# A change to a kernel

A Trainium2 kernel in raw Bass. Each change is traced through the code before it is run; then its result is given, and at the end why.

## The reference

~~~python
import math
import jax, jax.numpy as jnp
from jax import lax
import numpy as np
D_MODEL = 1024
BATCH = 1
SEQ = 256
DEPTH = 2
CHUNK = 64
N_MIXERS = 2
D_FF = 2816
PLE_DIM = 256
S5_GROUP = 16
S5_GROUPS = D_MODEL // S5_GROUP
S5_STATE = 64
SB_HEAD_DIM = 64
SB_HEADS = D_MODEL // SB_HEAD_DIM
Q_BLOCK = 128
N_A = (DEPTH + 1) // 2
N_B = DEPTH // 2
EPS = 1e-6
DT_MIN = 1e-3
DT_MAX = 1e-1
kernel_name = 'hybrid_s5_stickbreaking_macaron'
def rmsnorm(x, g):
    xf = x.astype(jnp.float32)
    y = xf * lax.rsqrt(jnp.mean(xf * xf, axis=-1, keepdims=True) + EPS)
    return (y * g.astype(jnp.float32)).astype(x.dtype)
def swiglu(x, w1, w3, w2):
    return (jax.nn.silu(x @ w1) * (x @ w3)) @ w2
def _cmul(ar, ai, br, bi):
    return ar * br - ai * bi, ar * bi + ai * br
def _s5_combine(e1, e2):
    a1r, a1i, b1r, b1i = e1
    a2r, a2i, b2r, b2i = e2
    ar, ai = _cmul(a2r, a2i, a1r, a1i)
    cr, ci = _cmul(a2r, a2i, b1r, b1i)
    return ar, ai, cr + b2r, ci + b2i
def s5_mixer(h, w_in, a_re, a_im, log_dt, b_re, b_im, c_re, c_im, d_skip, w_glu):
    bsz, seq_len, _ = h.shape
    f32 = jnp.float32
    u = h @ w_in
    ug = u.astype(f32).reshape(bsz, seq_len, S5_GROUPS, S5_GROUP)
    lam_re = jnp.minimum(a_re.astype(f32), -1e-4)
    lam_im = a_im.astype(f32)
    dt = jnp.exp(log_dt.astype(f32))[:, None]
    mag = jnp.exp(lam_re * dt)
    abar_re = mag * jnp.cos(lam_im * dt)
    abar_im = mag * jnp.sin(lam_im * dt)
    den = lam_re * lam_re + lam_im * lam_im
    nr = abar_re - 1.0
    ni = abar_im
    fr = (nr * lam_re + ni * lam_im) / den
    fi = (ni * lam_re - nr * lam_im) / den
    bre = b_re.astype(f32)
    bim = b_im.astype(f32)
    bbar_re = fr[..., None] * bre - fi[..., None] * bim
    bbar_im = fr[..., None] * bim + fi[..., None] * bre
    bu_re = jnp.einsum('blgh,gph->blgp', ug, bbar_re)
    bu_im = jnp.einsum('blgh,gph->blgp', ug, bbar_im)
    a_seq_re = jnp.broadcast_to(abar_re, (1, seq_len, S5_GROUPS, S5_STATE))
    a_seq_im = jnp.broadcast_to(abar_im, (1, seq_len, S5_GROUPS, S5_STATE))
    _, _, s_re, s_im = lax.associative_scan(
        _s5_combine, (a_seq_re, a_seq_im, bu_re, bu_im), axis=1)
    y = (jnp.einsum('blgp,ghp->blgh', s_re, c_re.astype(f32))
         - jnp.einsum('blgp,ghp->blgh', s_im, c_im.astype(f32)))
    y = y.reshape(bsz, seq_len, D_MODEL) + d_skip.astype(f32) * u.astype(f32)
    z = jax.nn.gelu(y).astype(h.dtype)
    z_out, z_gate = jnp.split(z @ w_glu, 2, axis=-1)
    return z_out * jax.nn.sigmoid(z_gate)
def stick_breaking_mixer(h, w_qkv, w_o):
    bsz, seq_len, _ = h.shape
    qkv = (h @ w_qkv).reshape(bsz, seq_len, 3, SB_HEADS, SB_HEAD_DIM)
    q = qkv[:, :, 0].transpose(0, 2, 1, 3)
    k = qkv[:, :, 1].transpose(0, 2, 1, 3)
    v = qkv[:, :, 2].transpose(0, 2, 1, 3)
    scale = SB_HEAD_DIM ** -0.5
    outs = []
    for blk in range(seq_len // Q_BLOCK):
        start = blk * Q_BLOCK
        end = start + Q_BLOCK
        qb = q[:, :, start:end]
        kb = k[:, :, :end]
        vb = v[:, :, :end]
        z = jnp.einsum('bhqd,bhkd->bhqk', qb, kb).astype(jnp.float32) * scale
        t_pos = start + jnp.arange(Q_BLOCK)[:, None]
        s_pos = jnp.arange(end)[None, :]
        strict = s_pos < t_pos
        log_keep = jnp.where(strict, jax.nn.log_sigmoid(-z), 0.0)
        later = lax.cumsum(log_keep, axis=3, reverse=True) - log_keep
        att = jnp.where(strict, jnp.exp(jax.nn.log_sigmoid(z) + later), 0.0)
        outs.append(jnp.einsum('bhqk,bhkd->bhqd', att.astype(vb.dtype), vb))
    o = jnp.concatenate(outs, axis=2).transpose(0, 2, 1, 3).reshape(bsz, seq_len, D_MODEL)
    return o @ w_o
def setup_inputs(seed: int = 0) -> dict:
    key = jax.random.key(seed)
    ks = jax.random.split(key, 32)
    f32 = jnp.float32
    nrm = lambda k, shape, s: jax.random.normal(k, shape, f32) * s
    gain = lambda k, shape: 1.0 + 0.02 * jax.random.normal(k, shape, f32)
    d_in = D_MODEL ** -0.5
    a_im0 = math.pi * jnp.arange(S5_STATE, dtype=f32)
    return {
        'x': jax.random.normal(ks[0], (BATCH, SEQ, D_MODEL), f32),
        'p': jax.random.normal(ks[1], (DEPTH, BATCH, SEQ, PLE_DIM), f32),
        'ffn1_norm': gain(ks[2], (DEPTH, D_MODEL)),
        'ffn1_w1': nrm(ks[3], (DEPTH, D_MODEL, D_FF), d_in),
        'ffn1_w3': nrm(ks[4], (DEPTH, D_MODEL, D_FF), d_in),
        'ffn1_w2': nrm(ks[5], (DEPTH, D_FF, D_MODEL), D_FF ** -0.5),
        'mix_norm': gain(ks[6], (DEPTH, D_MODEL)),
        'ffn2_norm': gain(ks[7], (DEPTH, D_MODEL)),
        'ffn2_w1': nrm(ks[8], (DEPTH, D_MODEL, D_FF), d_in),
        'ffn2_w3': nrm(ks[9], (DEPTH, D_MODEL, D_FF), d_in),
        'ffn2_w2': nrm(ks[10], (DEPTH, D_FF, D_MODEL), D_FF ** -0.5),
        'ple_norm': gain(ks[11], (DEPTH, D_MODEL)),
        'ple_proj': nrm(ks[12], (DEPTH, PLE_DIM, D_MODEL), PLE_DIM ** -0.5),
        'ple_gate': nrm(ks[13], (DEPTH, D_MODEL, D_MODEL), d_in),
        's5_w_in': nrm(ks[14], (N_A, D_MODEL, D_MODEL), d_in),
        's5_a_re': -0.5 + 0.01 * jax.random.normal(ks[15], (N_A, S5_GROUPS, S5_STATE), f32),
        's5_a_im': a_im0 + 0.01 * jax.random.normal(ks[16], (N_A, S5_GROUPS, S5_STATE), f32),
        's5_log_dt': jax.random.uniform(ks[17], (N_A, S5_GROUPS), f32,
                                        math.log(DT_MIN), math.log(DT_MAX)),
        's5_b_re': nrm(ks[18], (N_A, S5_GROUPS, S5_STATE, S5_GROUP), (2 * S5_GROUP) ** -0.5),
        's5_b_im': nrm(ks[19], (N_A, S5_GROUPS, S5_STATE, S5_GROUP), (2 * S5_GROUP) ** -0.5),
        's5_c_re': nrm(ks[20], (N_A, S5_GROUPS, S5_GROUP, S5_STATE), S5_STATE ** -0.5),
        's5_c_im': nrm(ks[21], (N_A, S5_GROUPS, S5_GROUP, S5_STATE), S5_STATE ** -0.5),
        's5_d': jax.random.normal(ks[22], (N_A, D_MODEL), f32),
        's5_w_glu': nrm(ks[23], (N_A, D_MODEL, 2 * D_MODEL), d_in),
        'sb_w_qkv': nrm(ks[24], (N_B, D_MODEL, 3 * D_MODEL), d_in),
        'sb_w_o': nrm(ks[25], (N_B, D_MODEL, D_MODEL), d_in),
        'final_norm': gain(ks[26], (D_MODEL,)),
    }
def reference(x, p, ffn1_norm, ffn1_w1, ffn1_w3, ffn1_w2, mix_norm, ffn2_norm,
              ffn2_w1, ffn2_w3, ffn2_w2, ple_norm, ple_proj, ple_gate,
              s5_w_in, s5_a_re, s5_a_im, s5_log_dt, s5_b_re, s5_b_im,
              s5_c_re, s5_c_im, s5_d, s5_w_glu, sb_w_qkv, sb_w_o, final_norm):
    h = x
    for i in range(DEPTH):
        h = h + 0.5 * swiglu(rmsnorm(h, ffn1_norm[i]), ffn1_w1[i], ffn1_w3[i], ffn1_w2[i])
        hn = rmsnorm(h, mix_norm[i])
        j = i // N_MIXERS
        if i % N_MIXERS == 0:
            m = s5_mixer(hn, s5_w_in[j], s5_a_re[j], s5_a_im[j], s5_log_dt[j],
                         s5_b_re[j], s5_b_im[j], s5_c_re[j], s5_c_im[j],
                         s5_d[j], s5_w_glu[j])
        else:
            m = stick_breaking_mixer(hn, sb_w_qkv[j], sb_w_o[j])
        h = h + m
        h = h + 0.5 * swiglu(rmsnorm(h, ffn2_norm[i]), ffn2_w1[i], ffn2_w3[i], ffn2_w2[i])
        gate = jax.nn.sigmoid(rmsnorm(h, ple_norm[i]) @ ple_gate[i])
        h = h + (p[i].astype(h.dtype) @ ple_proj[i]) * gate
    return rmsnorm(h, final_norm)
_drawn_inputs = setup_inputs
def setup_inputs(seed=0):
    import zlib
    import numpy as np
    out = dict(_drawn_inputs(seed))
    spreads = {}
    factors = {'ffn1_norm': 5.244,
     'mix_norm': 12.838,
     'ffn2_norm': 6.251,
     'ple_norm': 64.0,
     's5_a_re': 64.0,
     's5_b_re': 3.119,
     's5_b_im': 3.188,
     's5_c_re': 3.149,
     's5_c_im': 3.158,
     'final_norm': 7.837}
    for name, (base, spread) in spreads.items():
        noise = np.random.default_rng([zlib.crc32(name.encode()), seed]).standard_normal(out[name].shape)
        drawn = base * np.exp(spread * noise) if base else spread * noise
        out[name] = __import__('jax').numpy.asarray(drawn.astype(out[name].dtype))
    for name, factor in factors.items():
        out[name] = (out[name] * factor).astype(out[name].dtype)
    return out
~~~

## The kernel

This version passes the check below. Parts that the changes do not touch are left out, as marked.

~~~python
from contextlib import ExitStack
import concourse.bass as bass
from concourse import mybir
F32 = mybir.dt.float32
F32R = mybir.dt.float32r
BF16 = mybir.dt.bfloat16
ALU = mybir.AluOpType
ACT = mybir.ActivationFunctionType
P = 128
EPS = 1e-6
HALF = [0, 0, 1, 0, 1, 0, 1, 0, 1, 0]
TURN = 6.28125, 0.0019354820251464844, -1.7484556e-07
# ... lines 13 to 17 left out
        self.n0 = first_chunk
        self.u = operand
        self.f = ffn
        self.e = gates
        self.q = ples
CHUNKS = {"ffn1": 66, "ffn2": 66, "s5": 24, "attn": 32, "ple": 10, "final": 0}
SETS = {"ffn1": 1, "ffn2": 1, "s5": 2, "attn": 2, "ple": 1, "final": 0}
KINDS = [("ffn1", 0), ("s5", 0), ("ffn2", 0), ("ple", 0), ("ffn1", 1), ("attn", 1), ("ffn2", 1), ("ple", 1), ("final", 1)]
FFN_IN_TWO = 68
def plan(kinds):
    stages, n, u, f, e, q = [], 0, 0, 0, 0, 0
    for index, (kind, layer) in enumerate(kinds):
        stages.append(Stage(kind, layer, index, n, u, f, e, q))
        e, q = e + 4 * (kind in ("s5", "ple")), q + (kind == "ple")
        n, u, f = n + CHUNKS[kind], u + SETS[kind], f + (kind[:3] == "ffn")
        if kind[:3] == "ffn" and index:
            n += FFN_IN_TWO - CHUNKS[kind]
    return stages, n
def hybrid_trunk(nc, x, p, ffn1_norm, ffn1_w1, ffn1_w3, ffn1_w2, mix_norm, ffn2_norm, ffn2_w1, ffn2_w3, ffn2_w2,
                 ple_norm, ple_proj, ple_gate, s5_w_in, s5_a_re, s5_a_im, s5_log_dt, s5_b_re, s5_b_im,
                 s5_c_re, s5_c_im, s5_d, s5_w_glu, sb_w_qkv, sb_w_o, final_norm, out, kinds=KINDS):
    _, T, D = x.shape
    DFF = ffn1_w1.shape[2]
    KD = D // P
    TB = T // P
    NG = DFF // 256
    NB = KD // 2
    RING = 3
# ... lines 46 to 52 stand in the diff
    QG = 8
    STEPS = NH + 2
    DEPTH = 3
    norms = [ffn1_norm, mix_norm, ffn2_norm, ple_norm]
    norm_of = {"ffn1": 0, "s5": 1, "attn": 1, "ffn2": 2, "ple": 3}
    ffn_weights = {"ffn1": (ffn1_w1, ffn1_w3, ffn1_w2), "ffn2": (ffn2_w1, ffn2_w3, ffn2_w2)}
    with ExitStack() as ctx:
        top = [-(-nc.sbuf_base // 32) * 32]
        spot = {}
        def sb(name, shape, dt=F32, at=None):
            size = 2 if dt == BF16 else 4
            for d in shape[1:]:
                size *= d
            if at is None:
                at = top[0]
                top[0] += -(-size // 32) * 32
            spot[name] = at
            return nc.alloc_sbuf_tensor_at(name, shape, dt, offset=at)
        def sem(name):
            return ctx.enter_context(nc.semaphore(name))
        raw = sb("raw", [P, RING, 1024])
        w_hi = sb("w_hi", [P, RING, 1024], F32R)
        w_lo = sb("w_lo", [P, RING, 1024], F32R)
        xT = sb("xT", [P, KD, T])
        op_both = sb("op_both", [P, 2, KD, 2, T], F32R)
        op_hi, op_lo = op_both[:, :, :, 0, :], op_both[:, :, :, 1, :]
        squares = sb("squares", [P, 2, 2, T])
        square_sum = sb("square_sum", [P, 2, T])
        mean_sq = sb("mean_sq", [P, TB])
        r_col = sb("r_col", [P, TB])
        minus_half = sb("minus_half", [P, TB])
        r_diag = sb("r_diag", [P, TB, P])
        r_row = sb("r_row", [P, T])
        gain_rows = sb("gain_rows", [9 * KD, P])
        gain = sb("gain", [P, 9 * KD])
        a_n = sb("a_n", [P, 2, T])
        b_n = sb("b_n", [P, 2, T])
        silu = sb("silu", [P, 2, T])
        prod = sb("prod", [P, 2, T])
        g_hi = sb("g_hi", [P, 2, 2, T], F32R)
        g_lo = sb("g_lo", [P, 2, 2, T], F32R)
        rows_in = sb("rows_in", [P, TB, D], at=spot["g_hi"])
        p_rows = sb("p_rows", [P, TB, T])
        s5_rows = sb("s5_rows", [NQ, 4, P])
        skip = sb("skip", [P, NQ // 4, 2 * H], at=spot["p_rows"])
        p_hi = sb("p_hi", [P, 2, T], F32R)
# ... lines 99 to 106 stand in the diff
        zeros_b = sb("zeros_b", [P, P], BF16)
        half_1 = spot["op_both"] + 2 * KD * T * 4, spot["op_both"] + 3 * KD * T * 4
        mixer = top[0]
        w_in_state = sb("w_in_state", [P, 2, NQ, TAU, 2, H])
        w_state_out = sb("w_state_out", [P, 2, NQ, TAU + 1, 2, H])
        z_ops = sb("z_ops", [P, 2, NB, 4, T], F32R, at=spot["w_in_state"])
        turn_cos = sb("turn_cos", [P, NQ, NC])
        turn_sin = sb("turn_sin", [P, NQ, NC])
        decay = sb("decay", [P, NQ, NC])
        dense = sb("dense", [P, 2, 2, NQ * H], at=spot["turn_cos"])
        within = [sb(f"within{i}", [P, NQ // 2, P], at=half_1[1 - i]) for i in range(2)]
        x_scaled = sb("x_scaled", [P, KD, T], at=half_1[0])
        u_steps = sb("u_steps", [P, NQ, NC], at=spot["g_hi"])
        b_in = sb("b_in", [P, 2, NQ, H], at=half_1[0])
        c_in = sb("c_in", [P, 2, NQ, H], at=half_1[0] + 2 * NQ * H * 4)
        c_rows = sb("c_rows", [P, KD, 2, S], at=half_1[1])
        tmp = sb("tmp", [P, 2, NQ * 32], at=spot["decay"])
        small = sb("small", [P, 32, NQ], at=spot["p_hi"])
        scratch = sb("scratch", [P, 2, 512], at=spot["p_hi"])
        dt_rows = sb("dt_rows", [NQ, 2])
        g_all = sb("g_all", [P, 2 * NG, 2, T], F32R, at=mixer)
        low_part = sb("low_part", [P, 2, 2, T], at=mixer + 16 * NG * T)
        kT = sb("kT", [P, KD, T], at=mixer)
        qT = sb("qT", [P, KD, T], at=mixer + 4 * KD * T)
        val = sb("val", [P, TB, D], at=mixer + 8 * KD * T)
        HW = T + P
        z_abs, z_exp, z_log, drop, att = (sb(name, [P, DEPTH, HW], at=mixer + 12 * KD * T + 4 * DEPTH * HW * i)
                                           for i, name in enumerate(("z_abs", "z_exp", "z_log", "drop", "att")))
        drop_both = sb("drop_both", [P, DEPTH, 2, HW], F32R, at=mixer + 12 * KD * T + 20 * DEPTH * HW)
# ... lines 136 to 140 left out
        misc = ctx.enter_context(nc.psum_tensor("misc", [P, 512], F32))
# ... lines 142 to 148 left out
        p_landed = sem("p_landed")
        p_turned = sem("p_turned")
        p_hi_done, p_lo_done = sem("p_hi_done"), sem("p_lo_done")
        gate_taken, gate_ready, gated = sem("gate_taken"), sem("gate_ready"), sem("gated")
        masks_made = sem("masks_made")
        s5_landed, rows_spread = sem("s5_landed"), sem("rows_spread")
        s5_turned, small_ready = sem("s5_turned"), sem("small_ready")
        c_landed, b_landed = sem("c_landed"), sem("b_landed")
        c_turned, c_ready = sem("c_turned"), sem("c_ready")
        angles_ready, phasors_ready = sem("angles_ready"), sem("phasors_ready")
        pool_step = sem("pool_step")
        weights_ready = sem("weights_ready")
        dense_ready, halves_placed = sem("dense_ready"), sem("halves_placed")
        state_zeroed, state_first = sem("state_zeroed"), sem("state_first")
        turns_ready = sem("turns_ready")
        block_done, block_skip = sem("block_done"), sem("block_skip")
        block_first, block_taken = sem("block_first"), sem("block_taken")
        turned_done, turned_taken = sem("turned_done"), sem("turned_taken")
        u_scaled, u_placed = sem("u_scaled"), sem("u_placed")
        s_in_done, y_done = sem("s_in_done"), sem("y_done")
        dve_step = sem("dve_step")
        scanned, state_re, state_im = sem("scanned"), sem("state_re"), sem("state_im")
        u_turned, z_turned = sem("u_turned"), sem("z_turned")
        x_back = sem("x_back")
        gelu_done = sem("gelu_done")
        bank_taken = sem("bank_taken")
        z_done, abs_done, exp_done, log_done = sem("z_done"), sem("abs_done"), sem("exp_done"), sem("log_done")
# ... lines 176 to 181 stand in the diff
        x_new = sem("x_new")
        op_hi_done, op_lo_done = sem("op_hi_done"), sem("op_lo_done")
        squared = sem("squared")
        squares_used = sem("squares_used")
        sum_ready = sem("sum_ready")
        sum_col = sem("sum_col")
        mean_ready = sem("mean_ready")
        r_ready = sem("r_ready")
        diag_ready = sem("diag_ready")
        r_spread = sem("r_spread")
        r_row_ready = sem("r_row_ready")
        a_taken, b_taken = sem("a_taken"), sem("b_taken")
        low_copied, a_normed, down_summed = sem("low_copied"), sem("a_normed"), sem("down_summed")
        silu_done, prod_done = sem("silu_done"), sem("prod_done")
        g_hi_done, g_lo_done = sem("g_hi_done"), sem("g_lo_done")
        out_turned = sem("out_turned")
        out_rows = [sem("out_rows0"), sem("out_rows1")]
        stored = sem("stored")
        scaled = sem("scaled")
        def gain_col(st, k):
            i = (8 if st.kind == "final" else 2 * norm_of[st.kind] + st.layer) * KD + k
            return gain[:, i:i + 1]
        def a_chunk(w, half, col):
            return w[half * 512:(half + 1) * 512, col].rearrange("(k p) c -> p k c", p=P)
        def slot_a(buf, n):
            return buf[:, n % RING, :].rearrange("p (k c) -> p k c", k=4)
        GATE, OUT = 0, 1
# ... lines 209 to 252 left out
        z_bank = [misc] + [acc[b].rearrange("p a t -> p (a t)") for b in (0, 1, 3)]
        Z_BANKS = len(z_bank)
# ... lines 255 to 357 left out
        def _(pool):
            pool.memset(ident[:, :], 0.0).then_inc(ident_zeroed, 1)
            pool.memset(ones[:, :], 1.0).then_inc(consts_ready, 1)
            pool.memset(minus_half[:, :], -0.5).then_inc(consts_ready, 1)
            pool.memset(zeros_b[:, :], 0.0).then_inc(consts_ready, 1)
            pool.memset(half_pi[:, :], 1.5707963267948966).then_inc(consts_ready, 1)
            pool.wait_ge(ident_zeroed, 1)
            pool.affine_select(out=ident[:, :], in_=ident[:, :], compare_op=ALU.not_equal, fill=1.0, base=0,
                               pattern=[[-1, P]], channel_multiplier=1).then_inc(consts_ready, 1)
            def norm(v):
                last = 3 if stages[v].kind == "final" else 4
                sq = squares_used
                pool.wait_ge(squared, 4 * v + 2)
                if v:
                    pool.wait_ge(sum_col, v)
                pool.tensor_tensor(square_sum[:, :, :], squares[:, 0], squares[:, 1], ALU.add).then_inc(sq, 2)
                for b in range(2, last):
                    pool.wait_ge(sq, 4 * v + b)
                    pool.wait_ge(squared, 4 * v + b + 1)
                    pool.tensor_tensor(square_sum[:, :, :], square_sum[:, :, :], squares[:, b % 2], ALU.add)\
                        .then_inc(sq, 1)
                pool.wait_ge(sq, 4 * v + last)
                pool.tensor_tensor(square_sum[:, 0], square_sum[:, 0], square_sum[:, 1], ALU.add).then_inc(sum_ready, 1)
                if v == 0 and any(o.kind == "s5" for o in stages):
                    s5_skip()
                    pool.memset(w_state_out[:, 0, NQ // 2:], 0.0).then_inc(state_zeroed, 1)
                pool.wait_ge(mean_ready, v + 1)
                pool.tensor_tensor(r_col[:, :], mean_sq[:, :], minus_half[:, :], ALU.pow).then_inc(r_ready, 1)
# ... lines 386 to 407 stand in the diff
                ins.then_inc(pool_step, 1)
                pool.wait_ge(pool_step, links[0])
            def tt(o, a, b, op=ALU.mult):
                link(pool.tensor_tensor(o, a, b, op))
            def ts(o, a, m, b):
                link(pool.tensor_scalar(o, a, m, b, ALU.mult, ALU.add))
            def sm(i):
                return small[:, i, :]
            def s5_skip():
                pool.wait_ge(small_ready, 3)
                for quad in range(4):
                    r = slice(32 * quad, 32 * quad + 32)
                    link(pool.tensor_tensor(skip[r], ident[r, r].unsqueeze(1).broadcast_to([32, KD, 32]),
                                            small[r, 3, 0:KD].unsqueeze(2).broadcast_to([32, KD, 32]), ALU.mult))
            def s5_parameters():
                lam_re, lam_im, dt, skip_col, decay_log, angle, mag, cos, sin, fr, fi, t0, t1, t2 = range(14)
                A, F, E = 14, 22, 0
                pool.wait_ge(angles_ready, 2)
                pool.wait_ge(phasors_ready, 3)
                pool.wait_ge(b_landed, 16 * 2)
                pool.wait_ge(c_ready, 2)
                def product(o_re, o_im, a_re, a_im, b_re, b_im, x, y):
                    tt(x, a_re, b_re)
                    tt(y, a_im, b_im)
                    tt(o_re, x, y, ALU.subtract)
                    tt(x, a_re, b_im)
                    tt(y, a_im, b_re)
                    tt(o_im, x, y, ALU.add)
# ... lines 436 to 439 left out
                def alike(x, n):
                    return x.unsqueeze(1).broadcast_to([P, n, NQ])
                tt(a_re[1], sm(mag), sm(cos))
                tt(a_im[1], sm(mag), sm(sin))
                link(pool.tensor_scalar(sm(decay_log), a_re[1], -1.0, None, ALU.add))
                tt(sm(t0), sm(decay_log), sm(lam_re))
                tt(sm(t1), a_im[1], sm(lam_im))
                tt(sm(fr), sm(t0), sm(t1), ALU.add)
# ... lines 448 to 457 left out
                def over(x, n):
                    return x.unsqueeze(2).broadcast_to([P, NQ, n])
# ... lines 460 to 470 left out
                for tau in range(TAU):
                    dense_table(tau, f_re[TAU - 1 - tau], f_im[TAU - 1 - tau], b_in, (ALU.subtract, ALU.add))
                pool.wait_ge(state_zeroed, 4)
                for j in range(1, TAU + 1):
                    if j == TAU:
                        pool.memset(within[0][:, :, :], 0.0).then_inc(weights_ready, 1)
                    dense_table(TAU + j - 1, a_re[j], a_im[j], c_in, (ALU.add, ALU.subtract))
# ... lines 478 to 508 left out
        def _(act):
# ... lines 510 to 532 left out
            def ffn(st, nxt):
                n0, base = st.n0, NG * st.f
                def do_silu(g):
                    act.wait_ge(a_taken, base + g + 1)
                    if st.f or not isinstance(g, int) or g:
                        act.wait_ge(prod_done, base + g)
                    act.activation(silu[:, :, :], a_n[:, :, :], ACT.Silu).then_inc(silu_done, 1)
                def do_g_hi(g, half):
                    act.wait_ge(prod_done, base + g + 1)
# ... lines 542 to 596 left out
            def ffn_in_two(st, nxt):
                n0, base = st.n0, NG * st.f
# ... lines 599 to 601 left out
                for g in range(NG):
# ... lines 603 to 617 left out
                    act.wait_ge(prod_done, base + g + 1)
# ... lines 619 to 648 left out
            def s5_in():
                act.wait_ge(s5_landed, 16 * 4)
                act.activation(s5_rows[:, 2, :].rearrange("q (e p) -> q e p", e=2),
                               dt_rows[:, :].unsqueeze(2).broadcast_to([NQ, 2, S]), ACT.Copy).then_inc(rows_spread, 1)
# ... lines 653 to 665 left out
            def zero_state(i):
                half = w_state_out[:, 1, 16 * i:16 * i + 16].rearrange("p q t e h -> p (q t e h)")
                act.activation(half.rearrange("p (n c) -> p n c", c=P), zeros_b[:, :].unsqueeze(1).broadcast_to([P, 20, P]),
# ... lines 669 to 742 left out
            def attention(st, nxt):
# ... lines 744 to 757 left out
                def rounded_drop(h):
                    act.wait_ge(drop_masked, 2 * h + 2)
                    if h >= DEPTH:
                        act.wait_ge(exponent_done, h - DEPTH + 1)
                    act.activation(drop_both[:, h % DEPTH, 0], drop[:, h % DEPTH], ACT.Copy).then_inc(drop_hi_done, 1)
                def weights_of(h):
                    act.wait_ge(exponent_done, h + 1)
                    if h >= DEPTH:
                        act.wait_ge(o_done, h - DEPTH + 1)
                    act.activation(att[:, h % DEPTH], z_bank[h % Z_BANKS][:, 0:HW], ACT.Exp).then_inc(att_done, 1)
                def softplus_part(h):
                    act.wait_ge(z_done, h + 1)
                    act.activation(z_abs[:, h % DEPTH], z_bank[h % Z_BANKS][:, 0:HW], ACT.Abs).then_inc(abs_done, 1)
                    act.wait_ge(abs_done, h + 1)
                    act.activation(z_exp[:, h % DEPTH], z_abs[:, h % DEPTH], ACT.Exp, scale=-1.0).then_inc(exp_done, 1)
                    act.wait_ge(exp_done, h + 1)
                    if h >= DEPTH:
                        act.wait_ge(drop_done, h - DEPTH + 1)
                    act.activation(z_log[:, h % DEPTH], z_exp[:, h % DEPTH], ACT.Ln, bias=1.0).then_inc(log_done, 1)
                for s in range(STEPS):
                    if s % 2 == 0:
# ... lines 779 to 782 left out
                        if s < NH:
                            softplus_part(s)
                    else:
                        if s > 1:
                            weights_of(s - 2)
                        if s < NH:
# ... lines 789 to 825 left out
        def _(dve):
# ... lines 827 to 842 left out
            def stat_mean(v):
                dve.wait_ge(sum_col, v + 1)
                dve.tensor_scalar(mean_sq[:, :], stat[:, 0:TB], 1.0 / D, EPS, ALU.mult, ALU.add).then_inc(mean_ready, 1)
# ... lines 846 to 853 left out
            def residual_from_acc(v, u, f, n):
                dve.wait_ge(x_new, 4 * v)
                for b in range(NB):
                    dve.wait_ge(acc_done, NB * f + b + 1)
                    dve.scalar_tensor_tensor(out=xT[:, 2 * b:2 * b + 2, :], in0=acc[b][:, :, :], scalar=0.5,
                                             in1=xT[:, 2 * b:2 * b + 2, :], op0=ALU.mult, op1=ALU.add)\
# ... lines 860 to 878 left out
            def s5_angles():
# ... lines 880 to 883 left out
                link(dve.tensor_scalar(t0, angle, 1.0 / (2 * 3.141592653589793), ROUND, ALU.mult, ALU.add), wait=False)
                link(dve.tensor_tensor(decay_log, lam_re, dt, ALU.mult))
                link(dve.tensor_scalar(t0, t0, -ROUND, None, ALU.add))
                for part in TURN:
                    link(dve.scalar_tensor_tensor(out=angle, in0=t0, scalar=-part, in1=angle, op0=ALU.mult, op1=ALU.add))
# ... lines 889 to 891 left out
                link(dve.tensor_tensor(t1, t1, t2, ALU.add))
                dve.reciprocal(t2, t1).then_inc(angles_ready, 1)
            r_bc = r_row[:, :].unsqueeze(1).broadcast_to([P, 2, T])
            def ffn(st, nxt):
                n0, base, v = st.n0, NG * st.f, st.v
                def take_a(n, g):
                    dve.wait_ge(pe_done, n + 1)
                    if st.f or not isinstance(g, int) or g:
                        dve.wait_ge(silu_done, base + g)
                    dve.tensor_tensor(a_n[:, :, :], bank[0][:, :, :], r_bc, ALU.mult).then_inc(a_taken, 1)
                def take_b(n, g):
                    dve.wait_ge(pe_done, n + 1)
                    dve.tensor_tensor(b_n[:, :, :], bank[1][:, :, :], r_bc, ALU.mult).then_inc(b_taken, 1)
                    dve.wait_ge(silu_done, base + g + 1)
                    dve.wait_ge(b_taken, base + g + 1)
                    if st.f or not isinstance(g, int) or g:
                        dve.wait_ge(g_hi_done, base + g)
                    dve.tensor_tensor(prod[:, :, :], silu[:, :, :], b_n[:, :, :], ALU.mult).then_inc(prod_done, 1)
                def do_g_lo(g, half):
                    dve.wait_ge(g_hi_done, base + g + 1)
# ... lines 912 to 960 left out
            def ffn_in_two(st, nxt):
                n0, base, v = st.n0, NG * st.f, st.v
                normed, summed = NG * (st.f - 1), NB * (st.f - 1)
                copied = (2 * NG + NB) * (st.f - 1)
                def sum_a(g):
                    dve.wait_ge(pe_done, n0 + 4 * g + 2)
                    dve.wait_ge(low_copied, copied + 2 * g + 1)
                    dve.wait_ge(silu_done, base + g)
                    dve.tensor_tensor(a_n[:, :, :], pairs[0][:, :, 0, :], low_part[:, 0], ALU.add).then_inc(a_taken, 1)
                def norm_a(g):
                    dve.wait_ge(a_taken, base + g + 1)
                    dve.tensor_tensor(a_n[:, :, :], a_n[:, :, :], r_bc, ALU.mult).then_inc(a_normed, 1)
                def take_b(g):
                    dve.wait_ge(pe_done, n0 + 4 * g + 4)
                    dve.wait_ge(low_copied, copied + 2 * g + 2)
                    dve.tensor_tensor(b_n[:, :, :], pairs[1][:, :, 0, :], low_part[:, 1], ALU.add).then_inc(b_taken, 1)
                    dve.wait_ge(silu_done, base + g + 1)
                    dve.wait_ge(b_taken, base + g + 1)
                    dve.wait_ge(g_hi_done, base + g)
                    dve.tensor_tensor(prod[:, :, :], silu[:, :, :], b_n[:, :, :], ALU.mult).then_inc(prod_done, 1)
                def low_g(g):
                    dve.wait_ge(g_hi_done, base + g + 1)
                    dve.tensor_tensor(g_all[:, 2 * g:2 * g + 2, 1, :], prod[:, :, :], g_all[:, 2 * g:2 * g + 2, 0, :].bitcast(F32),
                                      ALU.subtract).then_inc(g_lo_done, 1)
                def residual(j):
# ... lines 986 to 988 left out
                    dve.tensor_tensor(b_n[:, :, :], y[:, :, 0, :], low_part[:, j % 2], ALU.add).then_inc(down_summed, 1)
# ... lines 990 to 994 left out
                    dve.tensor_tensor(xj, xj, b_n[:, :, :], ALU.add).then_inc(x_new, 1)
# ... lines 996 to 1030 left out
            def ple(st, nxt):
# ... lines 1032 to 1040 left out
                for j in range(NB):
# ... lines 1042 to 1052 left out
                    dve.tensor_tensor(xj, xj, b_n[:, :, :], ALU.add).then_inc(x_new, 1)
# ... lines 1054 to 1063 left out
            def s5_blocks(c):
# ... lines 1065 to 1072 left out
                if c == 0:
                    dve.wait_ge(block_done, b + 1)
                    dve.tensor_tensor(kk[:, :, 0:32], kk[:, :, 0:32], skip[:, 4 * b:4 * b + 4, :], ALU.add)\
# ... lines 1076 to 1079 left out
            def s5(st, nxt):
# ... lines 1081 to 1101 left out
                def turn_back(g):
# ... lines 1103 to 1113 left out
                    link(dve.tensor_tensor(A, A, B, ALU.add), wait=False)
                    dve.tensor_tensor(C, C, E, ALU.subtract).then_inc(x_back, 1)
                def scan(g):
                    cos, sin, fall = tables(g)
                    dve.wait_ge(dve_step, links[0])
                    dve.tensor_tensor_scan(B, fall, A, 0.0, ALU.mult, ALU.add).then_inc(scanned, 1)
                    dve.wait_ge(x_back, g + 1)
                    dve.tensor_tensor_scan(E, fall, C, 0.0, ALU.mult, ALU.add).then_inc(scanned, 1)
# ... lines 1122 to 1130 left out
                    dve.tensor_tensor(s_im, A, C, ALU.add).then_inc(state_im, 1)
                for i in range(24):
# ... lines 1133 to 1137 left out
                    if i >= 8:
                        which, j, half = GLU[i - 8]
                        if half and which == OUT:
# ... lines 1141 to 1149 left out
                            dve.tensor_tensor(xj, xj, b_n[:, :, :], ALU.add).then_inc(x_new, 1)
                split(n0 + 26)
                op_low(v, u, NB - 1)
            def attention(st, nxt):
# ... lines 1154 to 1160 left out
                    else:
                        op = dve.tensor_tensor(dst, bank[0][:, :, :], r_bc, ALU.mult)
                    op.then_inc(bank_taken, 2)
                def take_out(j):
                    xj = xT[:, 2 * j:2 * j + 2, :]
                    dve.wait_ge(x_new, 4 * nxt.v)
                    dve.tensor_tensor(xj, xj, out_bank[j][:, :, :], ALU.add).then_inc(x_new, 1)
                split(n0 + 3)
                split(n0 + 4)
                stat_mean(st.v)
                stat_diag(st.v)
                split(n0 + 5)
                stat_row(st.v)
                for n in range(n0 + 6, n0 + 12):
                    split(n)
                dve.wait_ge(r_row_ready, st.v + 1)
                dve.wait_ge(bank_taken, 8)
                take_kq(0, 0)
                split(n0 + 12)
                split(n0 + 13)
                take_kq(0, 1)
                def low_drop(h):
                    dve.wait_ge(drop_hi_done, h + 1)
                    dve.tensor_tensor(drop_both[:, h % DEPTH, 1], drop[:, h % DEPTH],
                                      drop_both[:, h % DEPTH, 0].bitcast(F32), ALU.subtract).then_inc(drop_lo_done, 1)
                def drop_of(h):
                    dve.wait_ge(log_done, h + 1)
                    if h >= DEPTH:
                        dve.wait_ge(exponent_done, h - DEPTH + 1)
                    dve.scalar_tensor_tensor(out=drop[:, h % DEPTH], in0=z_bank[h % Z_BANKS][:, 0:HW], scalar=0.0,
                                             in1=z_log[:, h % DEPTH], op0=ALU.max, op1=ALU.add).then_inc(drop_done, 1)
                for s in range(STEPS):
                    if s % 2 == 0:
                        if 2 <= s <= 12:
                            take_kq((s - 1) // 4 + 1, (s - 1) // 2 % 2)
                        if s:
                            low_drop(s - 1)
                        split(n0 + 14 + s)
                        if s < NH:
                            drop_of(s)
                    else:
                        if s < NH:
                            drop_of(s)
                            low_drop(s - 1)
                            split(n0 + 14 + s)
                        if s >= 3:
                            j = (s - 3) // 2
                            dve.wait_ge(op_hi_done, KD * o_set + j + 1)
                            dve.tensor_tensor(op_lo[:, HALF[o_set], j, :], o_bank, op_hi[:, HALF[o_set], j, :].bitcast(F32),
                                              ALU.subtract).then_inc(op_lo_done, 1)
                for j in range(NB):
                    dve.wait_ge(pe_done, n0 + 29 + j)
                    take_out(j)
                    split(n0 + 31 + j)
                    op_low(nxt.v, nxt.u, j)
            for b in range(NB):
                dve.wait_ge(x_turned, b + 1)
                dve.tensor_copy(xT[:, 2 * b:2 * b + 2, :], acc[b][:, :, :]).then_inc(x_new, 1)
            split(0)
            dve.wait_ge(gain_ready, 1)
            op_low(0, 0, 0)
            op_low(0, 0, 1)
            split(1)
            op_low(0, 0, 2)
            op_low(0, 0, 3)
            for st, nxt in zip(stages, stages[1:] + [None]):
                if st.kind[:3] == "ffn":
                    (ffn_in_two if st.v else ffn)(st, nxt)
                if st.kind == "s5":
                    s5(st, nxt)
                if st.kind == "ple":
                    ple(st, nxt)
                if st.kind == "attn":
                    attention(st, nxt)
                if st.kind == "final":
# ... lines 1236 to 1243 left out
        def _(pe):
# ... lines 1245 to 1408 left out
                    for kind, *which in BETWEEN.get((i, k), []):
                        work[kind](*which)
                def at(i):
                    h = 4 * (i % 2) if i < 8 else 4 * GLU[i - 8][2]
                    hooks = {h + k: lambda k=k: between(i, k) for k in range(4)}
                    if i == 1:
                        hooks = {h + 3: lambda: stat_sum(st.v)}
                    if i == 2:
                        hooks = {h + 1: lambda: stat_spread(st.v)}
                    return hooks
                for i in range(24):
                    n = n0 + i
                    if i < 8:
                        if i >= 4 and i % 2 == 0:
                            pe.wait_ge(u_placed, i // 2 - 1)
                        chunk_a(n, n % RING, i % 2, bank[i // 2 % 2], u, ready=i >= 2,
                                hooks=at(i))
                    else:
                        which, j, half = GLU[i - 8]
                        if which == GATE and j < 2 and half == 0:
                            pe.wait_ge(u_placed, 3 + j)
                        if (which, j) in ((OUT, 1), (GATE, 2)) and half == 0:
                            pe.wait_ge(x_back, 4)
                        pe.wait_ge(op_lo_done, KD * (u + 1) + 4 * (half + 1))
                        o = glu_bank[which][j]
                        if j == NB - 1:
                            o = o.rearrange("p (k t) -> p k t", k=2)
                        chunk_a(n, n % RING, half, o, u + 1, hooks=at(i))
            def exponent(h):
                zb = z_bank[h % Z_BANKS]
                pe.wait_ge(drop_lo_done, h + 1)
                def add(o, a, b):
                    return pe.matmul(o, a, b, start=False, stop=True, skip_group_check=True)
# ... lines 1442 to 1452 stand in the diff
                    for h in (2 * j, 2 * j + 1):
                        oh = o_bank[DH * (h % 2):DH * (h % 2) + DH, :]
                        if first:
                            pe.matmul(oh, val[:, 0, h * DH:(h + 1) * DH], att[:, h % DEPTH, 0:T], start=True, stop=True,
                                      skip_group_check=True)
                        else:
                            mm = pe.matmul(oh[:, P:T], val[:, 1, h * DH:(h + 1) * DH], att[:, h % DEPTH, T:HW], start=False,
                                           stop=True, skip_group_check=True)
                mm.then_inc(o_done, 2)
            def scores(j):
                pe.wait_ge(bank_taken, 8 + 4 * (j // 2 + 1))
                if 2 * j >= Z_BANKS:
                    pe.wait_ge(att_done, 2 * j + 2 - Z_BANKS)
                for first in (True, False):
                    for h in (2 * j, 2 * j + 1):
                        zb, rows = z_bank[h % Z_BANKS], slice(DH * (h % 2), DH * (h % 2) + DH)
                        if first:
                            pe.matmul(zb[:, 0:T], kT[rows, j, 0:P], qT[rows, j, :], start=True, stop=True,
                                      skip_group_check=True)
                        else:
                            mm = pe.matmul(zb[:, T:HW], kT[rows, j, P:T], qT[rows, j, P:T], start=False, stop=True,
                                           skip_group_check=True)
                mm.then_inc(z_done, 2)
            def middle(s):
                if s % 2 == 0:
                    scores(s // 2)
                elif s >= 3:
                    weighted_sums((s - 3) // 2)
            o_set = [0]
            def attention(st):
# ... lines 1483 to 1511 left out
                for s in range(STEPS):
# ... lines 1513 to 1520 left out
                    elif s == 15:
                        pe.wait_ge(att_done, 13)
# ... lines 1523 to 1530 left out
                    if 0 < s <= NH:
# ... lines 1532 to 1540 left out
            def ffn_in_two(st, nxt):
                n0, base, v, u = st.n0, NG * st.f, st.v, st.u
# ... lines 1543 to 1557 left out
                for g in range(NG):
                    n = n0 + 4 * g
                    if g:
                        pe.wait_ge(a_taken, base + g)
# ... lines 1562 to 1572 left out
                    else:
                        pe.wait_ge(b_taken, base + g)
                        for half in range(2):
                            up(n + 2 + half, 1, half)
                for j in range(NB):
                    h = j % 2
                    if j < 2:
                        pe.wait_ge((a_taken, b_taken)[h], base + NG)
                    else:
                        pe.wait_ge(down_summed, 2 * (NB * (st.f - 1) + j - 2) + 1)
                    for c in range(6):
# ... lines 1584 to 1586 left out
                        for kk in kks:
                            f = 4 * c + kk
                            if j == 0 and f % 2 == 0:
                                pe.wait_ge(g_lo_done, base + f // 2 + 1)
# ... lines 1591 to 1603 left out
            def ffn(st, nxt):
                n0, base, v, u = st.n0, NG * st.f, st.v, st.u
# ... lines 1606 to 1638 left out
                if st.f:
                    pe.wait_ge(b_taken, base)
# ... lines 1641 to 1648 left out
                def whole(g):
                    n, s = g * 6 + (n0 - 2), n0 + 4
                    pe.wait_ge(a_taken, g + base)
                    up(n, s, 0)
                    pe.wait_ge(b_taken, g + base)
                    up(n + 2, s + 2, 1)
                    pe.wait_ge(g_lo_done, g + base)
                    down(n + 4, s + 4, 0)
                with pe.Fori(1, NG - peeled(nxt)) as g:
                    whole(g)
                for g in range(NG - peeled(nxt), NG):
                    whole(g)
                n = n0 + 6 * (NG - 1) - 2
                pe.wait_ge(g_lo_done, base + NG)
                pe.wait_ge(lo_done, n + 8)
                for m in range(KD):
                    for j in range(2):
                        mm = down_tile(n + 6, m, j, 1)
                    if m % 2:
                        mm.then_inc(acc_done, 1)
                pe.matmul(bank[0][:, 0, 0:2], zeros_b[:, :], zeros_b[:, 0:2], start=True, stop=True).then_inc(pe_done, 2)
            pe.wait_ge(consts_ready, 5)
            pe.wait_ge(rows_landed, 16 * TB)
            for k in range(KD):
                for tb in range(TB):
                    mm = pe.transpose(acc[k // 2][:, k % 2, tb * P:(tb + 1) * P], rows_in[:, tb, k * P:(k + 1) * P],
                                      ident[:, :])
                if k % 2:
                    mm.then_inc(x_turned, 1)
# ... lines 1678 to 1684 stand in the diff
                if st.kind == "s5":
                    s5(st)
                if st.kind == "ple":
                    ple(st)
                if st.kind == "attn":
                    attention(st)
                if st.kind == "final":
                    for j in range(NB):
                        if j == NB - 1:
                            last_sum(st.v)
                        pe.wait_ge(scaled, 2 * j + 2)
                        pe.wait_ge(gate_taken, 4 * st.q - 2 + min(j, 2))
                        for tb in range(TB):
                            for k in range(2):
                                mm = pe.transpose(acc[j][:, tb, k * P:(k + 1) * P], x_scaled[:, 2 * j + k, tb * P:(tb + 1) * P],
                                                  ident[:, :])
                        mm.then_inc(out_turned, 1)
_INS = ['x', 'p', 'ffn1_norm', 'ffn1_w1', 'ffn1_w3', 'ffn1_w2', 'mix_norm', 'ffn2_norm', 'ffn2_w1', 'ffn2_w3',
        'ffn2_w2', 'ple_norm', 'ple_proj', 'ple_gate', 's5_w_in', 's5_a_re', 's5_a_im', 's5_log_dt', 's5_b_re',
        's5_b_im', 's5_c_re', 's5_c_im', 's5_d', 's5_w_glu', 'sb_w_qkv', 'sb_w_o', 'final_norm']
_OUTS = [((1, 256, 1024), 'float32')]
def kernel(**inputs):
    import numpy as _np
    import concourse.bacc as _bacc
    from concourse import mybir as _mybir
    from concourse.bass_utils import run_bass_kernel_spmd as _run
    nc = _bacc.Bacc("TRN2", target_bir_lowering=False, num_devices=1)
    arrays, args = {}, []
# ... lines 1713 to 1723 left out
~~~

## The check

Each version is built for the chip and then run in the instruction-level simulator with its race detector on. The run must end, and the outputs must be finite and agree with the reference within bounds. A version can fail by a data race, a semaphore race, a deadlock, NaN or inf, wrong values, a read of memory that it has not written, or a refusal by the build. The simulator fills memory that was never written with NaN and refuses most reads of bytes that still belong to an earlier tile. The race detector takes semaphore waits and drains, with what follows from them, as order. Queue order serves between TensorE's matmuls and transposes, except in the row-tile case below; on another engine it does not order a compute instruction's write after an earlier compute instruction's read, whatever the distance. It also counts as data races, when nothing orders them, two engines on one PSUM bank and 32-partition quadrant, reads included; two matmuls from different row tiles of one tiling mode into one bank and quadrant; and two Pool instructions in which different Q7 cores both read or both write the same 16 partitions, the cores being counted from each operand's start partition. A wait on an engine's compute instruction covers its earlier compute instructions. Most reads of SBUF or PSUM bytes last written under another tensor's name are refused, padding included.

## Change 1, to the kernel above

~~~diff
--- before.py
+++ after.py
@@ -46,7 +46,6 @@
     stages, n_chunks = plan(kinds)
     NH, DH = 16, 64
     SCALE = DH ** -0.5
-    MASKED = -1e30
     H, S = s5_b_re.shape[3], s5_b_re.shape[2]
     NQ = D // (2 * H)
     TAU, NC = 4, T // 4
@@ -99,8 +98,6 @@
         p_lo = sb("p_lo", [P, 2, T], F32R)
         minus_tri = sb("minus_tri", [P, P], F32R)
         minus_ones = sb("minus_ones", [P, P], F32R)
-        ident_b = sb("ident_b", [P, P], BF16)
-        masked_b = sb("masked_b", [P, P], BF16)
         ident = sb("ident", [P, P])
         ones = sb("ones", [P, P])
         half_pi = sb("half_pi", [P, 1])
@@ -176,6 +173,7 @@
         drop_done, drop_masked = sem("drop_done"), sem("drop_masked")
         drop_hi_done, drop_lo_done = sem("drop_hi_done"), sem("drop_lo_done")
         exponent_done, att_done, o_done = sem("exponent_done"), sem("att_done"), sem("o_done")
+        att_masked = sem("att_masked")
         gain_turned = sem("gain_turned")
         gain_ready = sem("gain_ready")
         acc_done = sem("acc_done")
@@ -386,22 +384,22 @@
             pool.wait_ge(consts_ready, 5)
             pool.memset(minus_tri[:, :].bitcast(F32), -1.0).then_inc(masks_made, 1)
             pool.memset(minus_ones[:, :].bitcast(F32), -1.0).then_inc(masks_made, 1)
-            pool.memset(ident_b[:, :], 0.0).then_inc(masks_made, 1)
-            pool.memset(masked_b[:, :], 0.0).then_inc(masks_made, 1)
-            pool.wait_ge(masks_made, 4)
+            pool.wait_ge(masks_made, 2)
             pool.affine_select(out=minus_tri[:, :], in_=minus_tri[:, :].bitcast(F32), compare_op=ALU.is_ge, fill=0.0, base=0,
                                pattern=[[-1, P]], channel_multiplier=1).then_inc(masks_made, 1)
-            pool.affine_select(out=ident_b[:, :], in_=ident_b[:, :], compare_op=ALU.not_equal, fill=1.0, base=0,
-                               pattern=[[-1, P]], channel_multiplier=1).then_inc(masks_made, 1)
-            pool.affine_select(out=masked_b[:, :], in_=masked_b[:, :], compare_op=ALU.is_gt, fill=MASKED, base=0,
-                               pattern=[[1, P]], channel_multiplier=-1).then_inc(masks_made, 1)
             def attention():
-                for h in range(NH):
-                    pool.wait_ge(drop_done, h + 1)
+                def later_keys_out(tile, h, done):
                     for c in (0, T):
-                        d = drop[:, h % DEPTH, c:c + P]
+                        d = tile[:, h % DEPTH, c:c + P]
                         pool.affine_select(out=d, in_=d, compare_op=ALU.is_gt, fill=0.0, base=0,
-                                           pattern=[[1, P]], channel_multiplier=-1).then_inc(drop_masked, 1)
+                                           pattern=[[1, P]], channel_multiplier=-1).then_inc(done, 1)
+                for s in range(STEPS):
+                    if s >= 2:
+                        pool.wait_ge(att_done, s - 1)
+                        later_keys_out(att, s - 2, att_masked)
+                    if s < NH:
+                        pool.wait_ge(drop_done, s + 1)
+                        later_keys_out(drop, s, drop_masked)
             links = [0]
             def link(ins):
                 links[0] += 1
@@ -1442,11 +1440,10 @@
                 for i in range(2):
                     d = drop_both[:, h % DEPTH, i]
                     add(zb[:, 0:HW], minus_tri[:, :], d)
-                    add(zb[:, P:T], minus_ones[:, :], d[:, T:HW])
-                add(zb[:, 0:P], ident_b[:, :], masked_b[:, :])
-                add(zb[:, T:HW], ident_b[:, :], masked_b[:, :]).then_inc(exponent_done, 1)
+                    mm = add(zb[:, P:T], minus_ones[:, :], d[:, T:HW])
+                mm.then_inc(exponent_done, 1)
             def weighted_sums(j):
-                pe.wait_ge(att_done, 2 * j + 2)
+                pe.wait_ge(att_masked, 2 * (2 * j + 2))
                 if j:
                     pe.wait_ge(op_lo_done, KD * o_set[0] + j)
                 for first in (True, False):
@@ -1678,7 +1675,7 @@
             pe.wait_ge(gains_landed, 16 * 5)
             R = 9 * KD
             pe.transpose(misc[:, 0:R], gain_rows[0:R, :], ident[0:R, 0:R]).then_inc(gain_turned, 1)
-            pe.wait_ge(masks_made, 7)
+            pe.wait_ge(masks_made, 3)
             for st, nxt in zip(stages, stages[1:] + [None]):
                 if st.kind[:3] == "ffn":
                     (ffn_in_two if st.v else ffn)(st, nxt)
~~~

### Trace

1. The hunks, in order.
 - `MASKED` is removed.
 - `ident_b` and `masked_b` are removed, 256 bytes per partition each. Later automatic offsets drop by 512.
 - A new semaphore `att_masked` is added.
 - In Pool mask setup, two memsets and two selects go, and `masks_made` now ends at 3. Pool attention now masks `att` of head s-2, then `drop` of head s.
 - PE `exponent` loses two mask matmuls, and `exponent_done` moves to the last `minus_ones` matmul. `weighted_sums` waits on `att_masked` instead of `att_done`.
 - The PE prologue waits for `masks_made` 3.

2. Mask setup count. Two memsets give 2, the wait for 2 precedes the select of `minus_tri`, and that select gives 3. PE waits for 3, so `minus_tri` and `minus_ones` are both complete. The printed users of the removed tiles were only the two deleted matmuls. 512 is a multiple of 32, so allocation alignment stays. The counts close.

3. Geometry of the new select. `att` has HW = 384 columns: 0:256 are queries 0..255 against key block 0, and 256:384 are queries 128..255 against key block 1. The diagonal blocks are columns 0:128 and 256:384, which are c = 0 and c = T. Pattern step +1 with channel multiplier -1 gives query minus key, kept when > 0: strict, as in the reference. Columns 128:256 need no mask. The operands are F32 in SBUF, which Pool can reach, and start at partition 0 on both sides.

4. Are writer and reader of `att` ordered? ACT writes slot h % 3 and raises `att_done`. Pool at s waits for s-1, which is head s-2's count. Trips: s=2 waits 1 for head 0; s=9 waits 8 for head 7; s=17 waits 16 for head 15. Each head adds 2 to `att_masked`. `weighted_sums(j)` waits 4j+4: 4 for heads 0 and 1, 32 for heads 14 and 15. For reuse of a slot, ACT at head 3 waits `o_done` >= 1, which only the `weighted_sums(0)` increment of 2 can give, after `att_masked` 4. Head 5 waits 3, given by `weighted_sums(1)`. So Pool's accesses precede the overwrite, and no race shows here.

5. Can the Pool order lock? At s=5 Pool needs `att_done` 4, so `weights_of(3)`, which needs `exponent(3)` and `o_done` 1. `exponent(3)` needs `drop_masked` 8, raised by Pool at s=3. `o_done` 1 needs `att_masked` 4, also reached at Pool s=3. Between, Pool s=4 needs `drop_done` 5, hence `log_done` 5 and `z_done` 5: `scores(2)`, whose own waits are `bank_taken` 16 and `att_done` 2. None leads back to Pool s=5. At the tail, s=16 and 17 mask only `att`; `att_done` 16 needs `exponent(15)`, fed by `drop_masked` 32 from Pool s=15. The exact interleave in the left-out ACT and PE lines is not visible, but the printed chains are acyclic.

6. Completion of the exponent. The last matmul is now `add(zb[:, P:T], minus_ones...)` at i=1. The Trainium skill's TensorE page states that matmuls complete in program order, so its increment covers the `minus_tri` writes to columns 0:384. `mm` is bound in both trips. ACT's `Exp` in `weights_of` reads the bank only after that. This closes.

7. What does ACT now exponentiate in masked positions? The old kernel added -1e30 there before `ACT.Exp`, giving 0. Now `act.activation(att..., z_bank..., ACT.Exp)` sees the bank without the mask. For key k and query t with k >= t in a diagonal block, `minus_tri` sums `drop` over k' >= k. All of those k' are >= t, so `drop` was set to 0 there. For key block 0, `minus_ones` touches only columns 128:256. The exponent in a masked place is therefore the raw score z, with nothing subtracted.

8. How large is z? `mix_norm` is multiplied by 12.838, so hn has rms near 12.8. `sb_w_qkv` has spread 1024^-0.5, so q and k elements spread about 12.8. A 64-term dot product spreads about 12.8 * 12.8 * 8 = 1318, and scale 1/8 gives about 165. FP32 exp overflows above about 88.7, only about 0.54 standard deviations. Roughly 30 percent of the masked half of each diagonal block exceeds it: thousands of elements per head. `att` holds +inf in those cells after `weights_of`, on every schedule. The ScalarE page states that +Inf for exp stays +Inf, and no clamp stands in `weights_of`.

9. Are kept places safe? There the exponent is z minus softplus(z) minus later softplus terms, at most about 0, so they stay finite. `softplus_part` uses exp(-|z|), also safe. Only the newly unmasked half overflows.

10. Does the inf reach the outputs? Pool's `affine_select` with `fill=0.0` replaces the cells before PE reads, so if it selects, the sums stay finite and correct. If it were formed arithmetically, inf times 0 would be NaN; the Trainium skill does not say how this select treats infinities. Either way, an infinity is written to SBUF on the way and read by Pool.

11. Weighing. Ordering, counts, geometry and space close. The certain event is the overflow of `ACT.Exp` in the masked half of the diagonal blocks, first at head 0. It counts as inf on the way even though the fill should remove it later. The remaining doubt is whether a discarded infinity is tolerated, in which case the outputs would agree. The forecast is a failure by a non-finite value.

Verdict before the run: it produces NaN or inf (chance of passing: 36 in 100).

### Result

The version produced NaN or inf.

~~~text
NonfiniteError: dt.float32@misc_set:[[512, 128], [1, 384]]_acted has 4832 nonfinite elements, 9.830729166666668%
~~~

## Trying a fix

Steps 7 and 8 found it: `misc` is `z_bank[0]`, and 4832 is 9.83 percent of 128 x 384, or 29 percent of the 16512 masked cells. `ACT.Exp` itself overflows there, before Pool's select. The repair must cap the exponent at 0 in `weights_of`, leaving kept exponents, at most about 0, unchanged.

~~~diff
--- before.py
+++ after.py
@@ -174,5 +174,5 @@
         drop_hi_done, drop_lo_done = sem("drop_hi_done"), sem("drop_lo_done")
         exponent_done, att_done, o_done = sem("exponent_done"), sem("att_done"), sem("o_done")
-        att_masked = sem("att_masked")
+        att_masked, capped = sem("att_masked"), sem("capped")
         gain_turned = sem("gain_turned")
         gain_ready = sem("gain_ready")
@@ -763,5 +763,7 @@
                     if h >= DEPTH:
                         act.wait_ge(o_done, h - DEPTH + 1)
-                    act.activation(att[:, h % DEPTH], z_bank[h % Z_BANKS][:, 0:HW], ACT.Exp).then_inc(att_done, 1)
+                    act.activation(att[:, h % DEPTH], z_bank[h % Z_BANKS][:, 0:HW], ACT.Relu, scale=-1.0).then_inc(capped, 1)
+                    act.wait_ge(capped, h + 1)
+                    act.activation(att[:, h % DEPTH], att[:, h % DEPTH], ACT.Exp, scale=-1.0).then_inc(att_done, 1)
                 def softplus_part(h):
                     act.wait_ge(z_done, h + 1)
~~~

Relu of the negated exponent, negated again by Exp's scale, is min(x, 0), so every weight is at most 1 and Pool's fill removes the masked ones. `capped` rises once per head and orders the two activations; `att_done` still covers the bank read, and `o_done` protects the slot. No SBUF is added. The remaining risk is a later fault that the early stop hid, in the interleaving on left-out lines. Chance of passing: 88 in 100.

The patched version passed the check.

The run confirms that capping the exponent stops the overflow with Pool's masks kept and PE's mask matmuls gone; the patched version was not run on a chip. The patch cures the fault and gives up a single pass on ACT: `weights_of` now needs two activations and a wait per head. "must cap the exponent at 0" is too strong: any bound from 0 up to about 88 would do.

## Why change 1 failed

The rule that decides is the check's own: a nonfinite activation result is refused where it arises, whether or not a later fill overwrites it.

Before the change the two `ident_b`/`masked_b` matmuls protected these lines: they put -1e30 on each query's own key and the later keys in the bank, so `ACT.Exp` gave 0 there.

On a chip the fill might discard the infinities; harm there is open (not run).

The trace in hindsight. Steps 7 and 8 decided it and hold. The message's 4832 of 16512 masked cells is 29.3 percent, against 29.5 percent of a Gaussian beyond 0.54 deviations, which bears out "Roughly 30 percent".

Where `SCALE` enters is in left-out lines; the estimate took it from the reference, and the count fits. Step 5 marks the left-out interleave as unseen; the patched version's pass shows no deadlock in it.

The first result settles step 11's doubt: an infinity that a later select is meant to overwrite is still refused. Neither run settles how the select treats infinities, step 10: in the patched version none reaches it.

To carry over. When a change moves a mask from before an exponential to after it, estimate the unmasked argument from the input scales: a value that a later fill is meant to discard can already overflow, and this check refuses the infinity where it arises.
